# A change to a kernel

A Trainium2 kernel in Tile for eight cores. Each change is traced through the code before it is run; then its result is given, and at the end why.

## The inputs

From the reference program:

~~~python
D_MODEL = 1024
BATCH = 1
SEQ = 256
DEPTH = 1
SB_HEAD_DIM = 64
SB_WIDTH = D_MODEL
SB_HEADS = SB_WIDTH // SB_HEAD_DIM
QUERY_BLOCK = 128
ML_HEADS = 4
ML_WIDTH = D_MODEL
ML_HEAD_DIM = ML_WIDTH // ML_HEADS
ML_CHUNK = 64
CONV_WIDTH = 4
N_EXPERTS = 32
TOP_K = 4
D_FF = D_MODEL
SWIGLU_LIMIT = 7.0
SWIGLU_ALPHA = 1.702
MOE_BLOCK = 128
N_MOD = 6
EPS = 1e-6
IN_SPLIT = (SB_WIDTH, SB_WIDTH, SB_WIDTH, 2 * ML_WIDTH, ML_WIDTH, ML_WIDTH, ML_HEADS, ML_HEADS, D_MODEL, D_MODEL)
N_IN = 3 * SB_WIDTH + 4 * ML_WIDTH + 2 * ML_HEADS + 2 * D_MODEL
kernel_name = "hybrid_stickbreak_mlstm_moe_adaln"
_drawn_inputs = setup_float32
def setup_float32(seed: int = 0) -> dict:
    key = jax.random.key(0)
    ks = jax.random.split(key, 24)
    f32 = jnp.float32
    nrm = lambda k, shape, s: jax.random.normal(k, shape, f32) * s
    return {
        "x": nrm(ks[0], (BATCH, SEQ, D_MODEL), 1.0),
        "c": nrm(ks[1], (BATCH, D_MODEL), 1.0),
        "ada_w": nrm(ks[2], (DEPTH, D_MODEL, N_MOD * D_MODEL), 0.2 * D_MODEL ** -0.5),
        "ada_b": nrm(ks[3], (DEPTH, N_MOD * D_MODEL), 0.02),
        "norm1_g": 1.0 + nrm(ks[4], (DEPTH, D_MODEL), 0.02),
        "w_in": nrm(ks[5], (DEPTH, D_MODEL, N_IN), D_MODEL ** -0.5),
        "conv_w": nrm(ks[6], (DEPTH, CONV_WIDTH, 2 * ML_WIDTH), CONV_WIDTH ** -0.5),
        "conv_b": nrm(ks[7], (DEPTH, 2 * ML_WIDTH), 0.02),
        "ml_b_i": nrm(ks[8], (DEPTH, ML_HEADS), 0.1),
        "ml_b_f": jnp.broadcast_to(jnp.linspace(3.0, 6.0, ML_HEADS, dtype=f32), (DEPTH, ML_HEADS))
                   + nrm(ks[9], (DEPTH, ML_HEADS), 0.1),
        "ml_norm_g": 1.0 + nrm(ks[10], (DEPTH, ML_WIDTH), 0.02),
        "w_branch_a": nrm(ks[11], (DEPTH, SB_WIDTH, D_MODEL), SB_WIDTH ** -0.5),
        "w_branch_b": nrm(ks[12], (DEPTH, ML_WIDTH, D_MODEL), ML_WIDTH ** -0.5),
        "w_out": nrm(ks[13], (DEPTH, D_MODEL, D_MODEL), D_MODEL ** -0.5),
        "norm2_g": 1.0 + nrm(ks[14], (DEPTH, D_MODEL), 0.02),
        "router_w": nrm(ks[15], (DEPTH, D_MODEL, N_EXPERTS), D_MODEL ** -0.5),
        "router_b": nrm(ks[16], (DEPTH, N_EXPERTS), 0.01),
        "expert_w1": nrm(ks[17], (DEPTH, N_EXPERTS, D_MODEL, 2 * D_FF), D_MODEL ** -0.5),
        "expert_b1": nrm(ks[18], (DEPTH, N_EXPERTS, 2 * D_FF), 0.01),
        "expert_w2": nrm(ks[19], (DEPTH, N_EXPERTS, D_FF, D_MODEL), D_FF ** -0.5),
        "expert_b2": nrm(ks[20], (DEPTH, N_EXPERTS, D_MODEL), 0.01),
        "final_g": 1.0 + nrm(ks[21], (D_MODEL,), 0.02),
    }
def setup_float32(seed=0):
    import zlib
    import numpy as np
    out = dict(_drawn_inputs(seed))
    spreads = {}
    factors = {'ada_b': 3.565,
     'norm1_g': 8.0,
     'conv_w': 3.561,
     'conv_b': 200.0,
     'ml_b_i': 200.0,
     'ml_b_f': 3.798,
     'ml_norm_g': 8.0,
     'norm2_g': 8.0,
     'router_b': 8.0,
     'expert_b1': 31.096,
     'expert_b2': 64.0,
     'final_g': 20.906}
    for name, (base, spread) in spreads.items():
        noise = np.random.default_rng([zlib.crc32(name.encode()), seed]).standard_normal(out[name].shape)
        drawn = base * np.exp(spread * noise) if base else spread * noise
        out[name] = jnp.asarray(drawn.astype(out[name].dtype))
    for name, factor in factors.items():
        out[name] = (out[name] * factor).astype(out[name].dtype)
    return out
def setup_inputs():
    return {k: jnp.asarray(v).astype(jnp.bfloat16) for k, v in setup_float32(0).items()}
~~~

## The kernel

This version passes the check below. Parts that the changes do not touch are left out, as marked.

~~~python
from concourse import mybir
import concourse.bass as bass
BF = mybir.dt.bfloat16
F = mybir.dt.float32
ALU = mybir.AluOpType
ACTF = mybir.ActivationFunctionType
# ... lines 7 to 13 stand in the diff
        "ada_w": (None, None, ax),
        "expert_w1": (None, ax, None, None),
# ... lines 16 to 33 stand in the diff
    psp = tc.psum_pool(name="ps", bufs=8)
    with sbp as sb, ringp as ring, wkp as wk, psp as ps:
        nps = [0]
        def bank(name, dt=F, n=512, parts=128):
            return ps.tile([parts, n], dt, name=name, tag="bank")
        def t(name, shape, dt=F, tag=None):
            return sb.tile(shape, dt, name=name, tag=tag or name)
        def slot(name, shape, dt=BF):
            return ring.tile(shape, dt, name=name, tag="ring")
        x2v = ins["x"][0]
        xt = t("xt", [128, 2, 1024], BF, "s1")
# ... lines 45 to 51 stand in the diff
            w = slot(f"adaw{j}", [128, 4, 768])
            S.dma_start(out=w[:], in_=ins["ada_w"][0, j * 512:(j + 1) * 512].rearrange("(k p) f -> p k f", p=128))
            adaw.append(w)
        S.dma_start(out=rows[48:56, :], in_=ins["norm1_g"][0, :].rearrange("(k p) -> k p", p=128))
        S.dma_start(out=rows[56:64, :], in_=ins["norm2_g"][0, :].rearrange("(k p) -> k p", p=128))
        for j in range(2):
# ... lines 58 to 99 stand in the diff
        S.dma_start(out=rb[:], in_=ins["router_b"][0:1, :])
        xo = t("xo", [128, 256], BF)
# ... lines 102 to 130 stand in the diff
            eng.memset(z[:], val)
            return z
        def asel(out, in_, pattern, op, fill, base, cm):
            P.affine_select(out=out, in_=in_, pattern=pattern, compare_op=op, fill=fill, base=base, channel_multiplier=cm)
        onesb = memset(V, "onesb", [128, 128], BF, 1.0)
        onesf = memset(V, "onesf", [128, 256], F, 1.0)
        identb = t("identb", [128, 128], BF)
        asel(identb[:], onesb[:], [[-1, 128]], ALU.is_equal, 0.0, 0, 1)
        identf = t("identf", [128, 128], F)
        V.tensor_copy(identf[:], identb[:])
        negone = memset(V, "negone", [128, 128], F, -1.0)
        ntri = t("ntri", [128, 128], F)
        asel(ntri[:], negone[:], [[-1, 128]], ALU.is_ge, 0.0, 0, 1)
        zer = memset(V, "zer", [128, 128], BF, 0.0)
        negm = t("negm", [128, 128], BF)
        asel(negm[:], zer[:], [[1, 128]], ALU.is_gt, -1e30, 0, -1)
        incm = t("incm", [128, 128], F)
        asel(incm[:], onesf[:, 0:128], [[1, 128]], ALU.is_ge, 0.0, 0, -1)
        strl = t("strl", [128, 128], BF)
        asel(strl[:], onesb[:], [[1, 128]], ALU.is_gt, 0.0, 0, -1)
        bones = memset(V, "bones", [128, 32, 4], F, 1.0 / 1024)
        asel(bones[:], bones[:], [[-4, 32], [0, 4]], ALU.is_ge, 0.0, 0, 1)
        asel(bones[:], bones[:], [[4, 32], [0, 4]], ALU.is_ge, 0.0, 3, -1)
        sel8 = t("sel8", [8, 2, 32, 4], F)
        V.memset(sel8[:], 1.0)
        asel(sel8[:], sel8[:], [[-1, 2], [0, 32], [-2, 4]], ALU.is_equal, 0.0, 0, 1)
# ... lines 157 to 176 stand in the diff
        V.tensor_scalar(sc[:], thc[:], 0.5, 0.5, op0=ALU.mult, op1=ALU.add)
        V.tensor_tensor(sc[:], sc[:], cc, op=ALU.mult)
        chl = t("chl", [128, 8, 2], BF)
        V.tensor_copy(chl[:, :, 0], sc[:])
        V.tensor_tensor(chl[:, :, 1], sc[:], chl[:, :, 0], op=ALU.subtract)
        mps = bank("mps")
# ... lines 183 to 186 left out
        V.tensor_reduce(mymod[:], mps[:, 0:12].rearrange("p (j h) -> p j h", h=2), axis=mybir.AxisListType.X, op=ALU.add)
        modg = t("modg", [128, 8, 6])
        with tc.collective(replica_groups=G8, shared_outs=[modg[:]], sems=1) as co:
            (r,) = co.sems
            inc = co.remote_dma_broadcast_einops(modg[:], mymod[:], remote_sem=r, repeat="R p f -> S p R f")
# ... lines 192 to 198 stand in the diff
        rst = t("rst", [128, 2])
        P.tensor_tensor(rst[:], ms[:], nhalf[:, 0:2], op=ALU.pow)
        rbp = bank("rbp")
        for b in range(2):
            dg = wk.tile([128, 128], F, name="dg")
            V.tensor_scalar(dg[:], identf[:], rst[:, b:b + 1], None, op0=ALU.mult)
            T.matmul(rbp[:, b * 128:(b + 1) * 128], onesf[:, 0:128], dg[:], start=True, stop=True)
        rbs = t("rbs", [128, 256])
        A.copy(rbs[:], rbp[:, 0:256])
        for k4 in range(2):
            xp = bank("xp", BF, 1024)
            for k in range(4):
                for b in range(2):
                    T.transpose(xp[:, k * 256 + b * 128:k * 256 + b * 128 + 128], xt[:, b, (k4 * 4 + k) * 128:(k4 * 4 + k + 1) * 128], identb[:])
            V.tensor_tensor(xnT[:, k4 * 4:k4 * 4 + 4, :], xp[:].rearrange("p (k t) -> p k t", k=4), rbs[:].unsqueeze(1).broadcast_to([128, 4, 256]), op=ALU.mult)
        mod = t("mod", [128, 48])
        V.tensor_tensor(mod[:], modg[:].rearrange("p r f -> p (r f)"), cols[:, 0:48], op=ALU.add)
        A1 = t("A1", [128, 8])
        V.scalar_tensor_tensor(A1[:], mod[:, 8:16], 1.0, cols[:, 48:56], op0=ALU.add, op1=ALU.mult)
        hh = t("hh", [128, 8, 256], BF, "s3")
        hl = t("hl", [128, 8, 256], BF, "s2")
# ... lines 220 to 383 stand in the diff
        mrow = t("mrow", [8, 256])
        V.tensor_scalar(mrow[:, 0:128], mrp[0:8, 0:128], 0.5, None, op0=ALU.mult)
        V.tensor_copy(mrow[:, 128:256], mrp[0:8, 128:256])
        for j in range(2):
# ... lines 388 to 394 stand in the diff
        T.matmul(gqp[:, 256:512], sel4[:].rearrange("k a b -> k (a b)"), fgr[:], start=True, stop=True)
        gq = t("gq", [128, 512])
# ... lines 397 to 405 stand in the diff
        V.tensor_tensor(rwh[:, :, 32:64], rwf[:], rwh[:, :, 0:32], op=ALU.subtract)
        rbf = t("rbf", [1, 32])
        rbps = bank("rbps")
# ... lines 409 to 444 stand in the diff
            T.matmul(sp_[:, 0:1], bones[:].rearrange("p a b -> p (a b)"), s1[:], start=True, stop=True)
            me = t(name + "m", [128, 1])
            V.tensor_scalar(me[:], sp_[:, 0:1], EPS, None, op0=ALU.add)
            rr = t(name + "r", [128, 1])
            P.tensor_tensor(rr[:], me[:], nhalf[:, 0:1], op=ALU.pow)
            return rr
        rr = rms_scale(x2[:], "n2")
        x2n = t("x2n", [128, 256], BF)
        V.tensor_scalar(x2n[:], x2[:], rr[:], None, op0=ALU.mult)
        X2 = t("X2", [128, 2, 1024], BF, "s2")
        Wall = t("Wall", [128, 2, 32])
        with tc.collective(replica_groups=G8, shared_outs=[X2[:]], sems=1, stream="x2") as co:
            (r,) = co.sems
            inc = co.remote_dma_broadcast_einops(X2[:], x2n[:], remote_sem=r, repeat="R (u b q) f -> S (R u) b (q f)", sizes=dict(b=2, q=4, u=16))
            co.wait_inc(r, inc, acquire=[X2[:]])
# ... lines 460 to 485 left out
        with tc.collective(replica_groups=G8, shared_outs=[Wall[:]], sems=1, stream="x2") as co:
            (r,) = co.sems
            inc = co.remote_dma_broadcast_einops(Wall[:], Wt[:], remote_sem=r, repeat="R (u b) e -> S (R u) b e", sizes=dict(b=2, u=16))
            co.wait_inc(r, inc, acquire=[Wall[:]])
# ... lines 490 to 498 left out
        V.scalar_tensor_tensor(pm[:, 0], mk_[:, 0], -1000.0, pp[:, 0:4], op0=ALU.mult, op1=ALU.add)
        V.scalar_tensor_tensor(pm[:, 1], mk_[:, 1], -1000.0, pp[:, 0:4], op0=ALU.mult, op1=ALU.add)
        V.tensor_tensor(pm[:, 1], pm[:, 1], mk_[:, 0], op=ALU.add)
        Sm = t("Sm", [128, 2, 4, CAP], BF)
        for b in range(2):
            V.tensor_tensor(Sm[:, b], iot[:].unsqueeze(1).broadcast_to([128, 4, CAP]), pm[:, b].unsqueeze(2).broadcast_to([128, 4, CAP]), op=ALU.is_equal)
        hg = t("hg", [128, 8, 4 * CAP], BF, "s3")
        for k in range(8):
            g_ = bank("g_")
            for b in range(2):
                T.matmul(g_[:, 0:4 * CAP], X2[:, b, k * 128:(k + 1) * 128], Sm[:, b].rearrange("p e n -> p (e n)"), start=(b == 0), stop=(b == 1))
            if k % 2:
                A.activation(hg[:, k, :], g_[:, 0:4 * CAP], ACTF.Identity, scale=A2[:, k:k + 1], bias=mod[:, 24 + k:25 + k])
            else:
# ... lines 513 to 523 stand in the diff
                T.transpose(sp2[:, e * 128:(e + 1) * 128], SW[:, b, e].rearrange("p d n -> p (d n)"), identb[:])
            V.tensor_copy(SWT[:, b].rearrange("p e t -> p (e t)"), sp2[:, 0:512])
        wtp = bank("wtp")
        for b in range(2):
            T.transpose(wtp[0:4, b * 128:(b + 1) * 128], Wo[:, b, :], identf[:])
# ... lines 529 to 532 left out
        acc = [[bank(f"acc{b}{j}") for j in range(2)] for b in range(2)]
        for b in range(2):
            for j in range(2):
                T.matmul(acc[b][j][:], WT4[:, b, :], b2[:, j * 512:(j + 1) * 512], start=True, stop=False, skip_group_check=True)
        for e in range(4):
            act = wk.tile([128, 8, CAP], BF, name="act")
            xe = hg[:, :, e * CAP:(e + 1) * CAP]
            for c in range(4):
                w = w1c[e, c]
                gl = bank("gl")
                for g in range(2):
                    for j in range(2):
                        dst = gl[:, (g * 2 + j) * CAP:(g * 2 + j + 1) * CAP]
# ... lines 546 to 557 left out
            yt = bank("yt")
            for k in range(8):
                for j in range(2):
                    T.matmul(yt[j * 64:j * 64 + CAP, :], act[:, k, :], w2c[e, k // 4][:, k % 4, j * 512:(j + 1) * 512], start=(k == 0), stop=(k == 7), skip_group_check=True)
            ys = wk.tile([128, 512], BF, name="ys")
            A.copy(ys[:], yt[:])
            for b in range(2):
                for j in range(2):
                    T.matmul(acc[b][j][:], SWT[j * 64:j * 64 + CAP, b, e, :], ys[j * 64:j * 64 + CAP, :], start=False, stop=(e == 3), skip_group_check=True)
        ymo = t("ymo", [128, 2, 1024], BF, "s1")
        for b in range(2):
            for j in range(2):
                if j:
# ... lines 571 to 585 stand in the diff
            co.wait_inc(r, inc, acquire=[fall[:]])
        S.dma_start(out=outs[0][0].flatten().rearrange("(r p f) -> p r f", r=8, p=128), in_=fall[:])
~~~

## The check

Each version is built for the chip and then run in the instruction-level simulator with its race detector on. The run must end, and the outputs must be finite and agree with the reference within bounds. A version can fail by a data race, a semaphore race, a deadlock, NaN or inf, wrong values, a read of memory that it has not written, or a refusal by the build. The simulator fills memory that was never written with NaN and refuses most reads of bytes that still belong to an earlier tile. Tile gives a tile its slot at its first write; tiles of one tag take their slots in the order in which the code first writes them, while other ready work may be reordered; a deadlock over slots is found when the kernel is built.

## Change 1, to the kernel above

~~~diff
--- before.py
+++ after.py
@@ -7,7 +7,8 @@
 G8 = [list(range(8))]
 EPS = 1e-6
 CAP = 64
-NRING = 12
+DEPTH = 3
+NRING = 14
 def input_shard_spec():
     ax = ("core_a", "core_b", "hbm")
     return {
@@ -16,18 +17,17 @@
         "expert_w2": (None, ax, None, None),
         "expert_b1": (None, ax, None),
         "expert_b2": (None, ax, None),
-        "w_out": (None, ax, None),
-        "w_branch_a": (None, None, ax),
-        "w_branch_b": (None, None, ax),
-        "ml_norm_g": (None, ax),
+        "w_out": (None, ("core_a", "core_b"), None),
+        "ml_norm_g": (None, ("core_a", "core_b")),
     }
 def kernel(tc, ins, outs):
     nc = tc.nc
     V, A, P, T, S = nc.vector, nc.scalar, nc.gpsimd, nc.tensor, nc.sync
-    pid = S.partition_id()
-    pidv = V.partition_id()
+    pida = nc.partition_id()
+    pid = pida
     hd = pid // 2
-    hv = pidv // 2
+    up = pid % 2
+    hv, pidv = hd, pid
     sbp = tc.sbuf_pool(name="sb", bufs=1)
     ringp = tc.sbuf_pool(name="ring", bufs=NRING)
     wkp = tc.sbuf_pool(name="wk", bufs=2)
@@ -45,7 +45,7 @@
         S.dma_start(out=xt[:], in_=x2v.rearrange("(b p) d -> p b d", p=128))
         rows = t("rows", [96, 128], BF)
         P.memset(rows[:], 0.0)
-        S.dma_start(out=rows[85:93, :], in_=ins["c"][0, :].rearrange("(k p) -> k p", p=128))
+        S.dma_start(out=rows[86:94, :], in_=ins["c"][0, :].rearrange("(k p) -> k p", p=128))
         S.dma_start(out=rows[0:48, :], in_=ins["ada_b"][0, :].rearrange("(k p) -> k p", p=128))
         adaw = []
         for j in range(2):
@@ -58,42 +58,40 @@
             S.dma_start(out=rows[64 + 8 * j:72 + 8 * j, :], in_=ins["conv_w"][0, :, bass.ds(hd * 256 + j * 1024, 256)].rearrange("t (c p) -> t c p", p=128))
         for j in range(2):
             S.dma_start(out=rows[80 + 2 * j:82 + 2 * j, :], in_=ins["conv_b"][0, bass.ds(hd * 256 + j * 1024, 256)].rearrange("(c p) -> c p", p=128))
-        S.dma_start(out=rows[84:85, :], in_=ins["ml_norm_g"][0:1, :])
+        S.dma_start(out=rows[84:86, :], in_=ins["ml_norm_g"][0, :].rearrange("(k p) -> k p", p=128))
         win = ins["w_in"][0].rearrange("(k p) f -> p k f", p=128)
+        SYNC = mybir.DependencyInfo(mybir.DependencyClass.Sync, mybir.DependencyReason.DATA)
+        dmas = []
+        def big(dst, src):
+            d = S.dma_start(out=dst, in_=src)
+            if len(dmas) >= DEPTH:
+                tc.add_manual_dep(d.ins, dmas[-DEPTH].ins.name, SYNC, reason="throttle")
+            dmas.append(d)
+            return d
         xnT = slot("xnT", [128, 8, 256], F)
-        po = pid * 128
-        WA = slot("WA", [128, 8, 512])
-        WB = slot("WB", [128, 8, 512])
-        WC = slot("WC", [128, 8, 512])
+        WQ = slot("WQ", [128, 8, 512])
+        WV = slot("WV", [128, 8, 512])
+        WX = slot("WX", [128, 8, 512])
         WD = slot("WD", [128, 4096])
-        wq, wkk, wo = WA[:, :, 0:128], WA[:, :, 128:256], WA[:, :, 384:512]
-        wmq, wmk = WB[:, :, 0:256], WB[:, :, 256:512]
-        wga, wgb = WC[:, :, 256:384], WC[:, :, 384:512]
-        wvs, wvm = WA[:, :, 256:384], WC[:, :, 0:256]
-        wba = WD[:, 0:1024].rearrange("p (k f) -> p k f", k=8)
-        wbb = WD[:, 1024:2048].rearrange("p (k f) -> p k f", k=8)
-        wout, wo2 = WD[:, 2048:3072], WD[:, 3072:4096]
         yall = slot("yall", [128, 8, 2, 256])
-        def wload(dst, off, n):
-            S.dma_start(out=dst, in_=win[:, :, bass.ds(off, n)])
-        wload(wq, po, 128)
-        wload(wkk, po + 1024, 128)
+        wq, wkk = WQ[:, :, 0:256], WQ[:, :, 256:512]
+        wv, wg = WV[:, :, 0:256], WV[:, :, 256:512]
+        wx, wo = WX[:, :, 0:256], WX[:, :, 256:512]
+        wout, wo2 = WD[:, 0:2048].rearrange("p (c f) -> p c f", c=2), WD[:, 2048:4096].rearrange("p (c f) -> p c f", c=2)
+        def wload(dst, off):
+            for j in range(2):
+                big(dst[:, 4 * j:4 * j + 4, :], win[:, 4 * j:4 * j + 4, bass.ds(off, 256)])
+        u3 = hd * 256 + up * 3072
+        wload(wq, u3)
+        wload(wkk, u3 + 1024)
         wif = t("wif", [128, 8, 8], BF)
-        wload(wif[:], 7168, 8)
+        S.dma_start(out=wif[:], in_=win[:, :, 7168:7176])
         bif = t("bif", [33, 4], BF)
         S.dma_start(out=bif[0:1, :], in_=ins["ml_b_i"][0:1, :])
         S.dma_start(out=bif[32:33, :], in_=ins["ml_b_f"][0:1, :])
-        wload(wvs, po + 2048, 128)
-        wload(wmq, hd * 256 + 3072, 256)
-        wload(wmk, hd * 256 + 4096, 256)
-        wload(wvm[:, :, 0:128], po + 5120, 128)
-        wload(wvm[:, :, 128:256], hd * 512 + 5248 - po, 128)
-        wload(wo, po + 6144, 128)
-        wload(wga, po + 7176, 128)
-        wload(wgb, po + 8200, 128)
-        S.dma_start(out=wba, in_=ins["w_branch_a"][0].rearrange("(k p) f -> p k f", p=128))
-        S.dma_start(out=wbb, in_=ins["w_branch_b"][0].rearrange("(k p) f -> p k f", p=128))
-        S.dma_start(out=wout, in_=ins["w_out"][0])
+        wload(wv, u3 + 2048)
+        wload(wg, hd * 256 + up * 1024 + 7176)
+        big(wout, ins["w_out"][0].rearrange("(c p) f -> p c f", p=128))
         rw = t("rw", [128, 8, 32], BF)
         S.dma_start(out=rw[:], in_=ins["router_w"][0].rearrange("(k p) e -> p k e", p=128))
         rb = t("rb", [1, 32], BF)
@@ -102,29 +100,22 @@
         S.dma_start(out=xo[:], in_=x2v[bass.ds(pid * 32, 32), :].rearrange("t (q f) -> (t q) f", q=4))
         fgr = t("fgr", [4, 256], BF)
         S.dma_start(out=fgr[:], in_=ins["final_g"][:].rearrange("(q f) -> q f", q=4))
-        b1 = t("b1", [4, 2048], BF)
-        S.dma_start(out=b1[:], in_=ins["expert_b1"][0])
+        b1 = t("b1", [128, 2048], BF)
+        P.memset(b1[:], 0.0)
+        S.dma_start(out=b1[0:4, :], in_=ins["expert_b1"][0])
         b2 = t("b2", [4, 1024], BF)
-        last_small = S.dma_start(out=b2[:], in_=ins["expert_b2"][0])
-        w1c, w2c, dmas = {}, {}, []
-        SYNC = mybir.DependencyInfo(mybir.DependencyClass.Sync, mybir.DependencyReason.DATA)
-        def chunk(dst, src):
-            d = S.dma_start(out=dst, in_=src)
-            if len(dmas) >= 4:
-                tc.add_manual_dep(d.ins, dmas[-4].ins.name, SYNC, reason="throttle")
-            else:
-                tc.add_manual_dep(d.ins, last_small.ins.name, SYNC, reason="throttle")
-            dmas.append(d)
+        S.dma_start(out=b2[:], in_=ins["expert_b2"][0])
+        w1c, w2c = {}, {}
         def load_expert(e):
             for c in range(4):
                 w = ring.tile([128, 8, 2, 256], BF, name=f"w1_{e}_{c}", tag="ring")
                 for g in range(2):
-                    chunk(w[:, :, g, :], ins["expert_w1"][0, e].rearrange("(k p) (g c f) -> g c p k f", p=128, g=2, c=4)[g, c])
+                    big(w[:, :, g, :], ins["expert_w1"][0, e].rearrange("(k p) (g c f) -> g c p k f", p=128, g=2, c=4)[g, c])
                 w1c[e, c] = w
             for c in range(2):
                 w = ring.tile([128, 4, 1024], BF, name=f"w2_{e}_{c}", tag="ring")
                 for g in range(2):
-                    chunk(w[:, 2 * g:2 * g + 2, :], ins["expert_w2"][0, e].rearrange("(c k p) f -> c p k f", p=128, c=4)[2 * c + g])
+                    big(w[:, 2 * g:2 * g + 2, :], ins["expert_w2"][0, e].rearrange("(c k p) f -> c p k f", p=128, c=4)[2 * c + g])
                 w2c[e, c] = w
         def memset(eng, name, shape, dt, val):
             z = t(name, shape, dt)
@@ -157,20 +148,20 @@
         sel4 = t("sel4", [4, 32, 4], BF)
         V.memset(sel4[:], 1.0)
         asel(sel4[:], sel4[:], [[0, 32], [-1, 4]], ALU.is_equal, 0.0, 0, 1)
-        selr = t("selr", [8, 8, 128], F)
+        selr = t("selr", [8, 8, 128], F, "s5")
         V.memset(selr[:], 1.0)
         asel(selr[:], selr[:], [[-1, 8], [0, 128]], ALU.is_equal, 0.0, 0, 1)
-        e4 = t("e4", [4, 4, CAP], BF)
+        e4 = t("e4", [128, 4, CAP], BF)
         V.memset(e4[:], 1.0)
         asel(e4[:], e4[:], [[-1, 4], [0, CAP]], ALU.is_equal, 0.0, 0, 1)
         iot = t("iot", [128, CAP], F)
         P.iota(iot[:], pattern=[[1, CAP]], base=-1000, channel_multiplier=0, allow_small_or_imprecise_dtypes=True)
-        nhalf = memset(V, "nhalf", [128, 256], F, -0.5)
+        nhalf = memset(V, "nhalf", [128, 2], F, -0.5)
         cps = bank("cps", BF, 1024)
         T.transpose(cps[:, 0:96], rows[:], identb[0:96, 0:96])
         cols = t("cols", [128, 96])
         V.tensor_copy(cols[:], cps[:, 0:96])
-        cc = cols[:, 85:93]
+        cc = cols[:, 86:94]
         thc = t("thc", [128, 8])
         A.activation(thc[:], cc, ACTF.Tanh, scale=0.5)
         sc = t("sc", [128, 8])
@@ -192,7 +183,7 @@
             co.wait_inc(r, inc, acquire=[modg[:]])
         ssq = t("ssq", [128, 2])
         for b in range(2):
-            sq = wk.tile([128, 1024], BF, name="sq")
+            sq = t(f"sq{b}", [128, 1024], BF, f"g{b}")
             A.activation(sq[:], xt[:, b, :], ACTF.Square, accum_out=ssq[:, b:b + 1])
         ms = t("ms", [128, 2])
         V.tensor_scalar(ms[:], ssq[:], 1.0 / 1024, EPS, op0=ALU.mult, op1=ALU.add)
@@ -220,164 +211,187 @@
         for k in range(8):
             A.activation(hh[:, k, :], xnT[:, k, :], ACTF.Identity, scale=A1[:, k:k + 1], bias=mod[:, k:k + 1])
             h3 = wk.tile([128, 256], F, name="h3")
-            P.tensor_scalar(h3[:], xnT[:, k, :], A1[:, k:k + 1], mod[:, k:k + 1], op0=ALU.mult, op1=ALU.add)
-            V.tensor_tensor(hl[:, k, :], h3[:], hh[:, k, :], op=ALU.subtract)
-        def projT(dst, w, lo=False):
+            V.scalar_tensor_tensor(h3[:], xnT[:, k, :], A1[:, k:k + 1], hh[:, k, :], op0=ALU.mult, op1=ALU.subtract)
+            (P if k % 2 else V).tensor_scalar(hl[:, k, :], h3[:], mod[:, k:k + 1], None, op0=ALU.add)
+        def projT(dst, w, c, lo=False):
             n = 16 if lo else 8
             for i in range(n):
                 k = i // 2 if lo else i
                 hx = hl if (lo and i % 2) else hh
-                T.matmul(dst, w[:, k, :], hx[:, k, :], start=(i == 0), stop=(i == n - 1))
-        qk = bank("qk")
-        projT(qk[:, 0:256], wq, True)
-        projT(qk[:, 256:512], wkk, True)
-        q3 = t("q3", [128, 256])
-        k3 = t("k3", [128, 256])
-        A.mul(q3[:], qk[:, 0:256], 0.125)
-        V.tensor_copy(k3[:], qk[:, 256:512])
-        wsel = memset(V, "wsel", [128, 8, 33], BF, 0.0)
-        V.tensor_copy(wsel[:, :, 0:1], wif[:, :, bass.ds(hv, 1)])
-        V.tensor_copy(wsel[:, :, 32:33], wif[:, :, bass.ds(hv + 4, 1)])
-        gps = bank("gps")
-        for k in range(8):
-            T.matmul(gps[0:33, 0:256], wsel[:, k, :], hh[:, k, :], start=(k == 0), stop=(k == 7))
-        zt = []
-        for hx in range(2):
-            z = bank(f"z{hx}")
-            sl = slice(hx * 64, hx * 64 + 64)
-            T.matmul(z[:, 0:256], k3[sl, 0:128], q3[sl, 0:256], start=True, stop=False, skip_group_check=True)
-            T.matmul(z[:, 256:384], k3[sl, 128:256], q3[sl, 128:256], start=False, stop=False, skip_group_check=True)
-            zt.append(z)
-        for hx in range(2):
-            z = zt[hx]
-            T.matmul(z[:, 0:128], identb[:], negm[:], start=False, stop=False, skip_group_check=True)
-            T.matmul(z[:, 256:384], identb[:], negm[:], start=False, stop=False, skip_group_check=True)
-        spz = t("spz", [128, 2, 384])
-        for hx in range(2):
-            A.activation(spz[:, hx, :], zt[hx][:, 0:384], ACTF.Softplus)
-        bff = t("bff", [33, 2])
-        V.tensor_scalar(bff[32:33, 0:1], bif[32:33, bass.ds(hv, 1)], -1.0, None, op0=ALU.mult)
-        V.tensor_copy(bff[0:1, 0:1], bif[0:1, bass.ds(hv, 1)])
-        spf = t("spf", [1, 256])
-        A.activation(spf[:], gps[32:33, 0:256], ACTF.Softplus, scale=-1.0, bias=bff[32:33, 0:1])
-        for hx in range(2):
-            z = zt[hx]
-            T.matmul(z[:, 0:256], ntri[:], spz[:, hx, 0:256], start=False, stop=False, skip_group_check=True)
-            T.matmul(z[:, 128:256], negone[:], spz[:, hx, 256:384], start=False, stop=False, skip_group_check=True)
-            T.matmul(z[:, 256:384], ntri[:], spz[:, hx, 256:384], start=False, stop=True, skip_group_check=True)
-        aT = t("aT", [128, 2, 384], BF)
-        for hx in range(2):
-            A.activation(aT[:, hx, :], zt[hx][:, 0:384], ACTF.Exp)
-        vps = bank("vps")
-        for b in range(2):
+                T.matmul(dst, w[:, k, c * 128:(c + 1) * 128], hx[:, k, :], start=(i == 0), stop=(i == n - 1))
+        def projV(dst):
+            for b in range(2):
+                for k in range(8):
+                    T.matmul(dst[:, b * 256:(b + 1) * 256], hh[:, k, b * 128:(b + 1) * 128], wv[:, k, :], start=(k == 0), stop=(k == 7))
+        yab = t("yab", [128, 2, 256], BF)
+        vsb = t("vsb", [128, 2, 256], BF)
+        wdiag = t("wdiag", [128, 20, 128], BF, "s6")
+        for i in range(20):
+            P.tensor_scalar(wdiag[:, i, :], identb[:], cols[:, 64 + i:65 + i], None, op0=ALU.mult)
+        def attention():
+            A.dma_start(out=wx, in_=ins["w_branch_a"][0, :, bass.ds(hd * 256, 256)].rearrange("(k p) f -> p k f", p=128))
+            vps = bank("vps")
+            for c in range(2):
+                qk = bank(f"qk{c}")
+                projT(qk[:, 0:256], wq, c, True)
+                projT(qk[:, 256:512], wkk, c, True)
+                q3 = t(f"q3{c}", [128, 256], F, f"b{c}")
+                k3 = t(f"k3{c}", [128, 256], F, f"d{c}")
+                A.mul(q3[:], qk[:, 0:256], 0.125)
+                V.tensor_copy(k3[:], qk[:, 256:512])
+                if c == 0:
+                    projV(vps)
+                    V.tensor_copy(vsb[:].rearrange("p b f -> p (b f)"), vps[:])
+                yp = bank(f"yp{c}")
+                for hx in range(2):
+                    z = bank(f"z{c}{hx}")
+                    sl = slice(hx * 64, hx * 64 + 64)
+                    T.matmul(z[:, 0:256], k3[sl, 0:128], q3[sl, 0:256], start=True, stop=False, skip_group_check=True)
+                    T.matmul(z[:, 256:384], k3[sl, 128:256], q3[sl, 128:256], start=False, stop=False, skip_group_check=True)
+                    T.matmul(z[:, 0:128], identb[:], negm[:], start=False, stop=False, skip_group_check=True)
+                    T.matmul(z[:, 256:384], identb[:], negm[:], start=False, stop=False, skip_group_check=True)
+                    spz = t(f"spz{c}{hx}", [128, 384], F, f"g{2 * c + hx}")
+                    A.activation(spz[:], z[:, 0:384], ACTF.Softplus)
+                    T.matmul(z[:, 0:256], ntri[:], spz[:, 0:256], start=False, stop=False, skip_group_check=True)
+                    T.matmul(z[:, 128:256], negone[:], spz[:, 256:384], start=False, stop=False, skip_group_check=True)
+                    T.matmul(z[:, 256:384], ntri[:], spz[:, 256:384], start=False, stop=True, skip_group_check=True)
+                    zs.append((c, hx, z, yp))
+            for c, hx, z, yp in zs:
+                aT = t(f"aT{c}{hx}", [128, 384], BF, f"a{2 * c + hx}")
+                A.activation(aT[:], z[:, 0:384], ACTF.Exp)
+                sl = slice(hx * 64, hx * 64 + 64)
+                vs = slice(c * 128 + hx * 64, c * 128 + hx * 64 + 64)
+                T.matmul(yp[sl, 0:256], vsb[:, 0, vs], aT[:, 0:256], start=True, stop=False, skip_group_check=True)
+                T.matmul(yp[sl, 128:256], vsb[:, 1, vs], aT[:, 256:384], start=False, stop=True, skip_group_check=True)
+                if hx:
+                    V.tensor_copy(yab[:, c, :], yp[:, 0:256])
+        zs = []
+        def mlstm():
+            A.dma_start(out=wo, in_=win[:, :, bass.ds(hd * 256 + 6144, 256)])
+            A.dma_start(out=wx, in_=ins["w_branch_b"][0, :, bass.ds(hd * 256, 256)].rearrange("(k p) f -> p k f", p=128))
+            wsel = memset(V, "wsel", [128, 8, 33], BF, 0.0)
+            V.tensor_copy(wsel[:, :, 0:1], wif[:, :, bass.ds(hv, 1)])
+            V.tensor_copy(wsel[:, :, 32:33], wif[:, :, bass.ds(hv + 4, 1)])
+            gps = bank("gps")
             for k in range(8):
-                T.matmul(vps[:, b * 128:(b + 1) * 128], hh[:, k, b * 128:(b + 1) * 128], wvs[:, k, :], start=(k == 0), stop=(k == 7))
-        vsb = t("vsb", [128, 2, 128], BF)
-        V.tensor_copy(vsb[:].rearrange("p b f -> p (b f)"), vps[:, 0:256])
-        yp = bank("yp")
-        for hx in range(2):
-            sl = slice(hx * 64, hx * 64 + 64)
-            T.matmul(yp[sl, 0:256], vsb[:, 0, sl], aT[:, hx, 0:256], start=True, stop=False, skip_group_check=True)
-            T.matmul(yp[sl, 128:256], vsb[:, 1, sl], aT[:, hx, 256:384], start=False, stop=True, skip_group_check=True)
-        yab = t("yab", [128, 2, 256], BF)
-        V.tensor_copy(yab[:, 0, :], yp[:, 0:256])
-        nB = t("nB", [1, 256])
-        V.tensor_tensor_scan(nB[:], onesf[0:1, :], spf[:], 0.0, op0=ALU.mult, op1=ALU.add)
-        gr = t("gr", [1, 256])
-        V.scalar_tensor_tensor(gr[:], gps[0:1, 0:256], bff[0:1, 0:1], nB[:], op0=ALU.add, op1=ALU.add)
-        r2 = t("r2", [1, 512])
-        V.tensor_tensor_scan(r2[:, 0:256], gr[:], gr[:], 0.0, op0=ALU.max, op1=ALU.max)
-        em = t("em", [1, 256])
-        V.tensor_tensor(em[:], nB[:], r2[:, 0:256], op=ALU.subtract)
-        V.tensor_scalar(em[:], em[:], 43.0, None, op0=ALU.min)
-        A.activation(r2[:, 256:512], em[:], ACTF.Exp)
-        gcp = bank("gcp")
-        for b in range(2):
-            T.matmul(gcp[:, b:b + 1], gr[0:1, b * 128:(b + 1) * 128], onesf[0:1, 0:1], start=True, stop=True)
-        gc = t("gc", [128, 2])
-        V.tensor_copy(gc[:], gcp[:, 0:2])
-        bcp = bank("bcp")
-        T.matmul(bcp[:], onesf[0:1, 0:128], r2[:], start=True, stop=True)
-        emt = t("emt", [128, 256])
-        A.copy(emt[:], bcp[:, 256:512])
-        dd = t("dd", [128, 384])
-        V.tensor_scalar(dd[:, 0:256], bcp[:, 0:256], gc[:, 0:1], 0.0, op0=ALU.subtract, op1=ALU.max)
-        V.tensor_scalar(dd[:, 256:384], bcp[:, 128:256], gc[:, 1:2], 0.0, op0=ALU.subtract, op1=ALU.max)
-        Wd = t("Wd", [128, 384])
-        A.activation(Wd[:], dd[:], ACTF.Exp, scale=-1.0)
-        P.tensor_tensor(Wd[:, 0:128], Wd[:, 0:128], incm[:], op=ALU.mult)
-        P.tensor_tensor(Wd[:, 256:384], Wd[:, 256:384], incm[:], op=ALU.mult)
-        def conv(w, cw, cb, dst):
-            cp = bank("cp")
+                T.matmul(gps[0:33, 0:256], wsel[:, k, :], hh[:, k, :], start=(k == 0), stop=(k == 7))
+            bff = t("bff", [33, 2])
+            V.tensor_scalar(bff[32:33, 0:1], bif[32:33, bass.ds(hv, 1)], -1.0, None, op0=ALU.mult)
+            V.tensor_copy(bff[0:1, 0:1], bif[0:1, bass.ds(hv, 1)])
+            spf = t("spf", [1, 256])
+            A.activation(spf[:], gps[32:33, 0:256], ACTF.Softplus, scale=-1.0, bias=bff[32:33, 0:1])
+            nB = t("nB", [1, 256])
+            V.tensor_tensor_scan(nB[:], onesf[0:1, :], spf[:], 0.0, op0=ALU.mult, op1=ALU.add)
+            gr = t("gr", [1, 256])
+            V.scalar_tensor_tensor(gr[:], gps[0:1, 0:256], bff[0:1, 0:1], nB[:], op0=ALU.add, op1=ALU.add)
+            mr_ = t("mr_", [1, 256])
+            V.tensor_tensor_scan(mr_[:], gr[:], gr[:], 0.0, op0=ALU.max, op1=ALU.max)
+            em = t("em", [1, 256])
+            V.tensor_tensor(em[:], nB[:], mr_[:], op=ALU.subtract)
+            V.tensor_scalar(em[:], em[:], 43.0, None, op0=ALU.min)
+            bcp = bank("bcp")
+            T.matmul(bcp[:, 0:256], onesf[0:1, 0:128], mr_[:], start=True, stop=True)
+            gcp = bank("gcp")
+            for b in range(2):
+                T.matmul(gcp[:, b:b + 1], gr[0:1, b * 128:(b + 1) * 128], onesf[0:1, 0:1], start=True, stop=True)
+                T.matmul(gcp[:, 2 + b:3 + b], em[0:1, b * 128:(b + 1) * 128], onesf[0:1, 0:1], start=True, stop=True)
+            gc = t("gc", [128, 4])
+            V.tensor_copy(gc[:], gcp[:, 0:4])
+            emt = t("emt", [128, 2])
+            A.activation(emt[:], gc[:, 2:4], ACTF.Exp)
+            dd = t("dd", [128, 384], F, "g1")
+            V.tensor_scalar(dd[:, 0:256], bcp[:, 0:256], gc[:, 0:1], 0.0, op0=ALU.subtract, op1=ALU.max)
+            V.tensor_scalar(dd[:, 256:384], bcp[:, 128:256], gc[:, 1:2], 0.0, op0=ALU.subtract, op1=ALU.max)
+            Wd = t("Wd", [128, 384], F, "g2")
+            A.activation(Wd[:], dd[:], ACTF.Exp, scale=-1.0)
+            P.tensor_tensor(Wd[:, 0:128], Wd[:, 0:128], incm[:], op=ALU.mult)
+            P.tensor_tensor(Wd[:, 256:384], Wd[:, 256:384], incm[:], op=ALU.mult)
+            qks = []
+            for n_, (w, c0) in enumerate(((wq, 0), (wkk, 8))):
+                cp = bank(f"cp{n_}")
+                for c in range(2):
+                    projT(cp[:, c * 256:(c + 1) * 256], w, c)
+                cs = t(f"cs{n_}", [128, 2, 256], BF, f"a{n_}")
+                if n_:
+                    V.tensor_copy(cs[:].rearrange("p c t -> p (c t)"), cp[:])
+                else:
+                    A.copy(cs[:].rearrange("p c t -> p (c t)"), cp[:])
+                dst = t(f"mqk{n_}", [128, 2, 256], BF, f"a{2 + n_}")
+                cv = bank(f"cv{n_}")
+                for c in range(2):
+                    o = cv[:, c * 256:(c + 1) * 256]
+                    T.matmul(o, wdiag[:, c0 + 6 + c, :], cs[:, c, :], start=(c == 0), stop=False, skip_group_check=True)
+                    T.matmul(o, wdiag[:, 16 + 2 * n_ + c, :], onesb2[:], start=False, stop=False, skip_group_check=True)
+                    for tap in (2, 1, 0):
+                        d = 3 - tap
+                        T.matmul(o[:, d:256], wdiag[:, c0 + 2 * tap + c, :], cs[:, c, 0:256 - d], start=False, stop=(tap == 0 and c == 1), skip_group_check=True)
+                th = t(f"th{n_}", [128, 512], F, f"g{3 if n_ else 0}")
+                A.activation(th[:], cv[:], ACTF.Tanh, scale=0.5)
+                V.scalar_tensor_tensor(dst[:].rearrange("p c t -> p (c t)"), th[:], 1.0, cv[:], op0=ALU.add, op1=ALU.mult)
+                qks.append(dst)
+            mq, mk = qks
+            vps = bank("vps2")
+            projV(vps)
+            A.copy(vsb[:].rearrange("p b f -> p (b f)"), vps[:])
+            sps = bank("sps")
             for c in range(2):
-                for k in range(8):
-                    T.matmul(cp[:, c * 256:(c + 1) * 256], w[:, k, c * 128:(c + 1) * 128], hh[:, k, :], start=(k == 0), stop=(k == 7))
+                T.matmul(sps[:, 0:256], mk[:, c, 0:128], mq[:, c, :], start=(c == 0), stop=False, skip_group_check=True)
             for c in range(2):
-                src = cp[:, c * 256:(c + 1) * 256]
-                ac = wk.tile([128, 256], F, name="ac")
-                A.activation(ac[:], src, ACTF.Identity, scale=cols[:, cw + 6 + c:cw + 7 + c], bias=cols[:, cb + c:cb + c + 1])
-                for tap in (2, 1, 0):
-                    d = 3 - tap
-                    V.scalar_tensor_tensor(ac[:, d:256], src[:, 0:256 - d], cols[:, cw + 2 * tap + c:cw + 2 * tap + c + 1], ac[:, d:256], op0=ALU.mult, op1=ALU.add)
-                th = wk.tile([128, 256], F, name="thq")
-                A.activation(th[:], ac[:], ACTF.Tanh, scale=0.5)
-                V.scalar_tensor_tensor(dst[:, c, :], th[:], 1.0, ac[:], op0=ALU.add, op1=ALU.mult)
-        mq = t("mq", [128, 2, 256], BF)
-        mk = t("mk", [128, 2, 256], BF)
-        conv(wmq, 64, 80, mq)
-        conv(wmk, 72, 82, mk)
-        vml = t("vml", [128, 2, 256], BF)
-        vp2 = bank("vp2")
-        for b in range(2):
-            for k in range(8):
-                T.matmul(vp2[:, b * 256:(b + 1) * 256], hh[:, k, b * 128:(b + 1) * 128], wvm[:, k, :], start=(k == 0), stop=(k == 7))
-        A.copy(vml[:].rearrange("p b f -> p (b f)"), vp2[:])
-        tho = t("tho", [128, 256])
-        thg = t("thg", [128, 2, 256])
-        op_ = bank("op_")
-        projT(op_[:, 0:256], wo)
-        A.activation(tho[:], op_[:, 0:256], ACTF.Tanh, scale=0.5)
-        sps = bank("sps")
-        for c in range(2):
-            T.matmul(sps[:, 0:256], mk[:, c, 0:128], mq[:, c, :], start=(c == 0), stop=False, skip_group_check=True)
-        for c in range(2):
-            T.matmul(sps[:, 256:384], mk[:, c, 128:256], mq[:, c, 128:256], start=False, stop=(c == 1), skip_group_check=True)
-        ST = t("ST", [128, 384], BF)
-        V.scalar_tensor_tensor(ST[:], sps[:, 0:384], 1.0 / 64, Wd[:], op0=ALU.mult, op1=ALU.mult)
-        nps_ = bank("nps_")
-        dps = bank("dps")
-        T.matmul(dps[:, 0:256], onesb[:], ST[:, 0:256], start=True, stop=False, skip_group_check=True)
-        T.matmul(dps[:, 128:256], onesb[:], ST[:, 256:384], start=False, stop=True, skip_group_check=True)
-        for c in range(2):
-            T.matmul(nps_[:, c * 256:c * 256 + 256], vml[:, 0, c * 128:(c + 1) * 128], ST[:, 0:256], start=(c == 0), stop=False, skip_group_check=True)
-            T.matmul(nps_[:, c * 256 + 128:c * 256 + 256], vml[:, 1, c * 128:(c + 1) * 128], ST[:, 256:384], start=False, stop=(c == 1), skip_group_check=True)
-        nsq = t("nsq", [128, 512], BF)
-        A.activation(nsq[:], nps_[:], ACTF.Square)
+                T.matmul(sps[:, 256:384], mk[:, c, 128:256], mq[:, c, 128:256], start=False, stop=(c == 1), skip_group_check=True)
+            ST = t("ST", [128, 384], BF, "b0")
+            V.scalar_tensor_tensor(ST[:], sps[:, 0:384], 1.0 / 64, Wd[:], op0=ALU.mult, op1=ALU.mult)
+            num = bank("num")
+            dps = bank("dps")
+            for c in range(2):
+                T.matmul(num[:, c * 256:c * 256 + 256], vsb[:, 0, c * 128:(c + 1) * 128], ST[:, 0:256], start=(c == 0), stop=False, skip_group_check=True)
+                T.matmul(num[:, c * 256 + 128:c * 256 + 256], vsb[:, 1, c * 128:(c + 1) * 128], ST[:, 256:384], start=False, stop=(c == 1), skip_group_check=True)
+            T.matmul(dps[:, 0:1], ST[:, 0:128], onesb[:, 0:1], start=True, stop=False, skip_group_check=True)
+            T.matmul(dps[:, 1:2], ST[:, 128:256], onesb[:, 0:1], start=False, stop=False, skip_group_check=True)
+            T.matmul(dps[:, 1:2], ST[:, 256:384], onesb[:, 0:1], start=False, stop=False, skip_group_check=True)
+            nsq = t("nsq", [128, 512], BF, "b1")
+            A.activation(nsq[:], num[:], ACTF.Square)
+            for b in range(2):
+                for c in range(2):
+                    T.matmul(dps[:, 2 + b:3 + b], nsq[:, c * 256 + b * 128:c * 256 + b * 128 + 128], onesq[:, 0:1], start=False, stop=(b == 1 and c == 1), skip_group_check=True)
+            op_ = bank("op_")
+            for c in range(2):
+                projT(op_[:, c * 256:(c + 1) * 256], wo, c)
+            tho = t("tho", [128, 512], F, "g0")
+            A.activation(tho[:], op_[:], ACTF.Tanh, scale=0.5)
+            dab = t("dab", [128, 2])
+            V.tensor_tensor(dab[:], dps[:, 0:2], emt[:], op=ALU.abs_max)
+            dsq = t("dsq", [128, 2])
+            V.scalar_tensor_tensor(dsq[:], dab[:], EPS, dab[:], op0=ALU.mult, op1=ALU.mult)
+            V.tensor_tensor(dsq[:], dps[:, 2:4], dsq[:], op=ALU.add)
+            rh = t("rh", [128, 2])
+            P.tensor_tensor(rh[:], dsq[:], nhalf[:], op=ALU.pow)
+            rhb = bank("rhb")
+            for b in range(2):
+                dg = wk.tile([128, 128], F, name="dg")
+                V.tensor_scalar(dg[:], identf[:], rh[:, b:b + 1], None, op0=ALU.mult)
+                T.matmul(rhb[:, b * 128:(b + 1) * 128], onesf[:, 0:128], dg[:], start=True, stop=True)
+            ngh = t("ngh", [128, 2])
+            V.tensor_scalar(ngh[:], cols[:, 84:86], 0.5, None, op0=ALU.mult)
+            rhs_ = t("rhs_", [128, 256], F, "d0")
+            A.copy(rhs_[:], rhb[:, 0:256])
+            V.scalar_tensor_tensor(tho[:], tho[:], 1.0, num[:], op0=ALU.add, op1=ALU.mult)
+            for c in range(2):
+                V.scalar_tensor_tensor(yab[:, c, :], tho[:, c * 256:(c + 1) * 256], ngh[:, c:c + 1], rhs_[:], op0=ALU.mult, op1=ALU.mult)
         onesq = memset(V, "onesq", [128, 128], BF, 1.0 / 256)
-        ssp = bank("ssp")
-        for c in range(2):
-            T.matmul(ssp[:, 0:256], onesq[:], nsq[:, c * 256:(c + 1) * 256], start=(c == 0), stop=(c == 1))
-        dab = t("dab", [128, 256])
-        A.activation(dab[:], dps[:, 0:256], ACTF.Abs)
-        V.tensor_tensor(dab[:], dab[:], emt[:], op=ALU.max)
-        dsq = t("dsq", [128, 256])
-        V.scalar_tensor_tensor(dsq[:], dab[:], EPS, dab[:], op0=ALU.mult, op1=ALU.mult)
-        V.tensor_tensor(dsq[:], ssp[:, 0:256], dsq[:], op=ALU.add)
-        rh = t("rh", [128, 256])
-        P.tensor_tensor(rh[:], dsq[:], nhalf[:], op=ALU.pow)
-        ngh = t("ngh", [128, 1])
-        V.tensor_scalar(ngh[:], cols[:, 84:85], 0.5, None, op0=ALU.mult)
-        u1 = t("u1", [128, 256])
-        V.scalar_tensor_tensor(u1[:], nps_[:, 0:256], ngh[:], rh[:], op0=ALU.mult, op1=ALU.mult)
-        V.scalar_tensor_tensor(yab[:, 1, :], tho[:], 1.0, u1[:], op0=ALU.add, op1=ALU.mult)
+        onesb2 = memset(V, "onesb2", [128, 256], BF, 1.0)
+        with tc.If(up < 1) as cmp:
+            attention()
+        with cmp.Else():
+            mlstm()
         with tc.collective(replica_groups=G8, shared_outs=[yall[:]], sems=1) as co:
             (r,) = co.sems
             inc = co.remote_dma_broadcast_einops(yall[:], yab[:], remote_sem=r, repeat="R p c f -> S p R c f")
             co.wait_inc(r, inc, acquire=[yall[:]])
         gp = bank("gp")
-        projT(gp[:, 0:256], wga)
-        projT(gp[:, 256:512], wgb)
-        A.activation(thg[:].rearrange("p a b -> p (a b)"), gp[:], ACTF.Tanh, scale=0.5)
+        for c in range(2):
+            projT(gp[:, c * 256:(c + 1) * 256], wg, c)
+        thg = t("thg", [128, 512], F, "g2")
+        A.activation(thg[:], gp[:], ACTF.Tanh, scale=0.5)
         mrp = bank("mrp")
         T.transpose(mrp[0:8, 0:128], mod[:, 16:24], identf[:])
         T.transpose(mrp[0:8, 128:256], mod[:, 40:48], identf[:])
@@ -388,7 +402,7 @@
             gb_ = bank("gb_")
             for k in range(4):
                 T.matmul(gb_[:, k * 128:(k + 1) * 128], selr[:, j * 4 + k, :], mrow[:, 0:128], start=True, stop=True)
-            V.tensor_tensor(wo2[:, j * 512:(j + 1) * 512], gb_[:], wout[:, j * 512:(j + 1) * 512], op=ALU.mult)
+            V.tensor_tensor(wo2[:, :, j * 512:(j + 1) * 512], wout[:, :, j * 512:(j + 1) * 512], gb_[:].unsqueeze(1).broadcast_to([128, 2, 512]), op=ALU.mult)
         gqp = bank("gqp")
         for j in range(2):
             T.matmul(gqp[:, j * 128:(j + 1) * 128], sel8[:, j].rearrange("k a b -> k (a b)"), mrow[:, 128:256], start=True, stop=True)
@@ -397,9 +411,9 @@
         A.copy(gq[:], gqp[:])
         A2 = t("A2", [128, 8])
         V.scalar_tensor_tensor(A2[:], mod[:, 32:40], 1.0, cols[:, 56:64], op0=ALU.add, op1=ALU.mult)
-        rwf = t("rwf", [128, 8, 32])
-        rwh = t("rwh", [128, 8, 64], BF)
-        rw3 = t("rw3", [128, 8, 32])
+        rwf = t("rwf", [128, 8, 32], F, "a1")
+        rwh = t("rwh", [128, 8, 64], BF, "a2")
+        rw3 = t("rw3", [128, 8, 32], F, "a0")
         V.tensor_copy(rw3[:], rw[:])
         V.tensor_tensor(rwf[:], rw3[:], A2[:].unsqueeze(2).broadcast_to([128, 8, 32]), op=ALU.mult)
         V.tensor_copy(rwh[:, :, 0:32], rwf[:])
@@ -409,36 +423,43 @@
         for k in range(8):
             T.matmul(rbps[0:1, 0:32], mod[:, 24 + k:25 + k], rw3[:, k, :], start=(k == 0), stop=(k == 7))
         V.tensor_tensor(rbf[:], rbps[0:1, 0:32], rb[:], op=ALU.add)
+        ysel = t("ysel", [128, 4, 512], BF, "s5")
+        yav = yall[:].rearrange("p (h u) c t -> p h u (c t)", u=2)
+        for i in range(2):
+            V.tensor_copy(ysel[:, 2 * i:2 * i + 2, :], yav[:, 2 * i:2 * i + 2, bass.ds(up, 1), :].rearrange("p h u t -> p (h u) t"))
         mp = bank("mp")
-        for c, w in ((0, wba), (1, wbb)):
+        for c in range(2):
             for k in range(8):
-                T.matmul(mp[:, c * 256:(c + 1) * 256], w[:, k, :], yall[:, k, c, :], start=(k == 0), stop=(k == 7))
-        m2 = t("m2", [128, 2, 256])
+                T.matmul(mp[:, c * 256:(c + 1) * 256], wx[:, k, c * 128:(c + 1) * 128], ysel[:, k // 2, (k % 2) * 256:(k % 2 + 1) * 256], start=(k == 0), stop=(k == 7))
+        mT = t("mT", [128, 2, 256], BF)
         for c in range(2):
-            V.scalar_tensor_tensor(m2[:, c, :], thg[:, c, :], 1.0, mp[:, c * 256:(c + 1) * 256], op0=ALU.add, op1=ALU.mult)
-        mT = t("mT", [128, 256], BF)
-        V.tensor_tensor(mT[:], m2[:, 0, :], m2[:, 1, :], op=ALU.add)
+            V.scalar_tensor_tensor(mT[:, c, :], thg[:, c * 256:(c + 1) * 256], 1.0, mp[:, c * 256:(c + 1) * 256], op0=ALU.add, op1=ALU.mult)
         ymix = t("ymix", [128, 2, 1024], BF, "s1")
-        mTv = mT[:].rearrange("p (t b) -> p b t", b=2)
+        mTv = mT[:].rearrange("p c (t b) -> p c b t", b=2)
         for b in range(2):
             for j in range(2):
                 o_ = bank("o_")
-                T.matmul(o_[:], mTv[:, b, :], wo2[:, j * 512:(j + 1) * 512], start=True, stop=True)
+                for c in range(2):
+                    T.matmul(o_[:], mTv[:, c, b, :], wo2[:, c, j * 512:(j + 1) * 512], start=(c == 0), stop=(c == 1))
                 if j:
                     A.copy(ymix[:, b, 512:1024], o_[:])
                 else:
                     V.tensor_copy(ymix[:, b, 0:512], o_[:])
-        def rscatter(dst, src):
-            with tc.collective(replica_groups=G8, shared_outs=[dst[:]], shared_ins=[src[:]], sems=1) as co:
+        def a2a_sum(name, src):
+            ra = t(name, [128, 8, 256], BF, "s4")
+            with tc.collective(replica_groups=G8, shared_outs=[ra[:]], sems=1) as co:
                 (r,) = co.sems
-                inc = co.remote_dma_broadcast_einops(dst[:], src[:], remote_sem=r, reduce="R (S u) b (q f) -> S (u b q) f", op=ALU.add, sizes=dict(b=2, q=4, f=256))
-                co.wait_inc(r, inc, acquire=[dst[:]], acquire_for_writing=[src[:]])
-        xr = t("xr", [128, 256], BF)
-        rscatter(xr, ymix)
+                inc = co.remote_dma_broadcast_einops(ra[:], src[:], remote_sem=r, rearrange="R (S u) b (q f) -> S (u b q) R f", sizes=dict(b=2, q=4, f=256))
+                co.wait_inc(r, inc, acquire=[ra[:]])
+            sm = bank("sm")
+            for k in range(8):
+                T.matmul(sm[:, 0:256], identb[:], ra[:, k, :], start=(k == 0), stop=(k == 7))
+            return sm
+        xr = a2a_sum("ra1", ymix)
         x2 = t("x2", [128, 256])
-        V.tensor_tensor(x2[:], xr[:], xo[:], op=ALU.add)
+        V.tensor_tensor(x2[:], xr[:, 0:256], xo[:], op=ALU.add)
         def rms_scale(xx, name):
-            sqs = wk.tile([128, 256], F, name="sqs")
+            sqs = t(name + "q", [128, 256], F, "d1")
             s1 = t(name + "s", [128, 1])
             V.tensor_tensor_reduce(sqs[:], xx, xx, 1.0, 0.0, ALU.mult, ALU.add, s1[:])
             sp_ = bank("sp_")
@@ -513,11 +534,11 @@
                 V.tensor_scalar(hg[:, k, :], g_[:, 0:4 * CAP], A2[:, k:k + 1], mod[:, 24 + k:25 + k], op0=ALU.mult, op1=ALU.add)
         Wh = t("Wh", [128, 2, 4])
         V.tensor_scalar(Wh[:], Wo[:], 0.5, None, op0=ALU.mult)
-        SW = t("SW", [128, 2, 4, 2, CAP], BF)
+        SW = t("SW", [128, 2, 4, 2, CAP], BF, "g0")
         for b in range(2):
             for d in range(2):
                 V.tensor_tensor(SW[:, b, :, d, :], Sm[:, b], Wh[:, b].unsqueeze(2).broadcast_to([128, 4, CAP]), op=ALU.mult)
-        SWT = t("SWT", [128, 2, 4, 128], BF)
+        SWT = t("SWT", [128, 2, 4, 128], BF, "g1")
         for b in range(2):
             sp2 = bank("sp2", BF, 1024)
             for e in range(4):
@@ -571,15 +592,14 @@
                     A.copy(ymo[:, b, 512:1024], acc[b][j][:])
                 else:
                     V.tensor_copy(ymo[:, b, 0:512], acc[b][j][:])
-        mr = t("mr", [128, 256], BF)
-        rscatter(mr, ymo)
-        x3 = t("x3", [128, 256])
-        V.tensor_tensor(x3[:], mr[:], gq[:, 0:256], op=ALU.mult)
+        mr = a2a_sum("ra2", ymo)
+        x3 = t("x3", [128, 256], F, "b0")
+        V.tensor_tensor(x3[:], mr[:, 0:256], gq[:, 0:256], op=ALU.mult)
         V.tensor_tensor(x3[:], x3[:], x2[:], op=ALU.add)
         r3 = rms_scale(x3[:], "n3")
         fo = t("fo", [128, 256], BF)
         V.scalar_tensor_tensor(fo[:], x3[:], r3[:], gq[:, 256:512], op0=ALU.mult, op1=ALU.mult)
-        fall = t("fall", [128, 8, 256], BF)
+        fall = t("fall", [128, 8, 256], BF, "s6")
         with tc.collective(replica_groups=G8, shared_outs=[fall[:]], sems=1) as co:
             (r,) = co.sems
             inc = co.remote_dma_broadcast_einops(fall[:], fo[:], remote_sem=r, repeat="R p f -> S p R f")
~~~

### Trace

1. The hunks in order.
   - Head: `NRING` 12→14, `DEPTH = 3`, coarser shards for `w_out` and `ml_norm_g`, `w_branch_*` unsharded, ids from `nc.partition_id()`, new `up`.
   - `rows`: `ml_norm_g` in rows 84:86, `c` in 86:94.
   - Weights: ring slots `WQ`, `WV`, `WX`, `WD`, loads through `big` with a throttle.
   - `b1` widened to [128, 2048] with a memset; expert loads use `big`.
   - Constants: `selr` on tag `s5`, `e4` on 128 partitions, `nhalf` [128, 2]; `sq{b}` on `g{b}`.
   - Mixer: `attention()` and `mlstm()` under `tc.If(up < 1)`/`Else`, with tags `a0..a3`, `b0`, `b1`, `d0`, `d1`, `g0..g3`; `wdiag` on `s6`.
   - After it: `ysel` on `s5`, `wx` and `wo2` in halves, `rwf`/`rwh`/`rw3` on `a*`.
   - `a2a_sum` replaces `rscatter`, with `ra` on `s4` and a PSUM sum; `sqs` on `d1`, `SW`/`SWT` on `g0`/`g1`, `x3` on `b0`, `fall` on `s6`.

2. Rows and columns. Conv weights fill 64..79 and conv bias 80..83. `cols[:, 84:86]` is the norm gain and `cc = cols[:, 86:94]` is `c`. `wdiag` reads columns 64+0 to 64+19 = 83. These agree.

3. Projection offsets. `u3 = hd * 256 + up * 3072`. For `up=0` the offsets are 0, 1024 and 2048 plus `hd*256`. For `up=1` they are 3072, 4096 and 5120, which are the mLSTM q, k and v in `IN_SPLIT`. The gate starts at 7176 or 8200 and `wo` at 6144. A group is 256 columns, so four SB heads per even core. Correct.

4. Ring. Before the expert tiles come `adaw0`, `adaw1`, `WQ`, `WV`, `WD`, `xnT`, `WX` and `yall`: 8 of 14. The calls of `load_expert` are in omitted lines, so their place is not judged. The slots add 2 × 8192 bytes; the whole total cannot be formed with certainty because of omitted tiles.

5. PSUM in `attention()`. First writes run `qk0`, `vps`, `z00`, `z01`, `qk1`, `z10`, `z11`, `yp0`, `yp1`. `qk0` and `vps` are freed by `A.mul`, `V.tensor_copy(k3[:]...)` and the `vsb` copy, provided those copies get their own SBUF slots. Eight banks suffice if the SBUF side moves. That proviso needs the tag lists.

6. PSUM accumulation in `mlstm()`. In `dps` only `dps[:, 0:1]` has `start=True`. The Trainium skill's PSUM page says that this clears the written bits of the whole bank on the quadrants written, so columns 1, 2 and 3 overwrite first and add afterwards. Column 1 gets two matmuls, columns 2 and 3 two each over `c`. `cv` and `num` follow the same pattern with `start=(c == 0)` on one matmul. Sound.

7. mLSTM arithmetic. `gcp[:, 2 + b:3 + b]` puts `em` on partitions by time, matching `dps[:, 0:2]`. `abs_max` with a positive `emt` gives max(|den|, emt). `rhb` broadcasts `rh` back through `diag(rh)`. Each VectorE instruction has one PSUM tensor: `dps` with `emt`, `num` with `tho`, `cv` with `th`. Legal as to the PSUM operands, and consistent.

8. Tags on the single-buffer pool: `sbp = tc.sbuf_pool(name="sb", bufs=1)`, and `t` uses `tag=tag or name`. Each tag holds one live tile. Lists in order of first write:
   - `g0`: `sq0`; `spz00` or `th0` then `tho`; `SW`. Each is finished before the next is needed.
   - `g1`: `sq1`; `spz01` or `dd`; `SWT`. `g2`: `spz10` or `Wd`; `thg`. `g3`: `spz11` or `th1`. Fine.
   - `a0`: `aT00` or `cs0`; `rw3`. `a1`: `aT01` or `cs1`; `rwf`. `a2`: `aT10` or `mqk0`; `rwh`. `a3`: `aT11` or `mqk1`. Fine.
   - `d0`: `k30` or `rhs_`. `d1`: `k31`, `n2q`, `n3q`. Fine.
   - `b0`: `q30` or `ST`; `x3`. Fine.
   - `b1`: `q31` from `t(f"q3{c}", [128, 256], F, f"b{c}")` at c = 1, and `nsq` from `t("nsq", [128, 512], BF, "b1")`.

   Is `b1` used elsewhere as a name with the default tag? Yes: `b1 = t("b1", [128, 2048], BF)` has no tag argument, so its tag is `"b1"` too.

9. Lifetime of the bias tile. It is first written by `P.memset(b1[:], 0.0)` and the DMA of `expert_b1`, long before the `If`. No printed line up to the `If` reads it. It holds the first-layer expert bias, and the only lines that form `gl` besides the loop headers are the omitted lines 546 to 557. `e4`, the selector [expert, CAP] widened alongside it, likewise has no printed reader apart from its own `asel`. The exact read is unseen, but a bias of `gl` can be added only in the expert phase, and `gl` depends on `hg`, hence on `X2`, `x2`, `ymix`, `yall` and `yab`.

10. Following the cycle. On c = 1 of `attention()`, `A.mul(q3[:], qk[:, 0:256], 0.125)` needs the single `b1` slot. That slot is freed only when every accessor of the bias tile is done, the expert matmuls included. Those need `yab`, which is written in the branch by `V.tensor_copy(yab[:, c, :], yp[:, 0:256])`, and for c = 1 that comes after `z10` and `z11`, which read `q31`. So `q31` waits for the bias tile and the bias tile waits for `q31`. In `Else`, `A.activation(nsq[:], num[:], ACTF.Square)` would wait in the same way. Could reordering help by writing `q31` before the bias tile? No: tiles of one tag are first written in code order, and the bias memset comes first. The cycle stands on every schedule.

11. Remaining tags. `s5`: `selr` is last read by the `gb_` matmuls, before `ysel` is written. `s6`: `wdiag` ends in the mixer, long before `fall`. `s1`: `xt`, `ymix`, `ymo`. `s4`: `ra1` is summed into `sm` before `ra2`. The bias `b2` has its own tag, since `f"b{c}"` stops at 1. No second clash.

12. `ysel` picks `up` within each pair of cores. For k = 0, 3, 7 it reads slot k//2 = 0, 1, 3 and half 0, 1, 1, matching features `k*128`. `a2a_sum` places tokens as (u b q), which matches `xo`. Neither adds a fault.

13. Weighing. A certain fault is the reuse of tag `b1` on a one-slot pool: the live bias tile blocks `q31` and `nsq`, while its later readers need the mixer's output. A slot deadlock is found when the kernel is built, ahead of any value or race check. The forecast is a deadlock; the remaining doubt is the omitted lines that read `b1`.

Verdict before the run: it deadlocks (chance of passing: 4 in 100).

### Result

The version deadlocked.

~~~text
concourse.bass_interp.DeadlockException: Deadlock detected!
Tile X2_870 (needed by I-873, InstRemoteDMABroadcastHostgenTriggerAnt from kernel.py::477) is waiting for a slot of tag 's2' of pool 'sb' (bufs=1); all of that tag's slots are held by hl_317.
Tile q31_498 (needed by I-377, BassTileConditionalBlock from kernel.py::382) is waiting for a slot of tag 'b1' of pool 'sb' (bufs=1); all of that tag's slots are held by b1_158.
If the tiles on a line above must be live at the same time, raise bufs= for their tag or give some of them another tag.
Core 0, ins I-736, InstRemoteDMABroadcastHostgenTriggerAnt from kernel.py::386 deadlocked waiting for instruction I-541, InstDMACopy from kernel.py::270 to start in instruction I-736
Core 0, ins I-736, InstRemoteDMABroadcastHostgenTriggerAnt from kernel.py::386 deadlocked waiting for instruction I-388, InstDMACopy from kernel.py::232 to start in instruction I-736
Core 0, ins I-738, InstRemoteDMABroadcastHostgenTriggerAnt from kernel.py::388 deadlocked waiting for instruction I-735, InstTensorScalarPtr from kernel.py::379 to complete in instruction I-738
Core 0, ins I-738, InstRemoteDMABroadcastHostgenTriggerAnt from kernel.py::388 deadlocked waiting for instruction I-540, InstTensorCopy from kernel.py::267 to complete in instruction I-738
Core 0, ins I-738, InstRemoteDMABroadcastHostgenTriggerAnt from kernel.py::388 deadlocked waiting for instruction I-531, InstTensorCopy from kernel.py::267 to complete in instruction I-738
Core 0, ins I-738, InstRemoteDMABroadcastHostgenTriggerAnt from kernel.py::388 deadlocked waiting for instruction I-734, InstTensorScalarPtr from kernel.py::379 to complete in instruction I-738
Core 0, ins I-738, InstRemoteDMABroadcastHostgenTriggerAnt from kernel.py::388 deadlocked waiting for instruction I-736, InstRemoteDMABroadcastHostgenTriggerAnt from kernel.py::386 to complete in instruction I-738
[cut]
~~~

## Why change 1 failed

Another version passed the same check. Against the failing version (the hunks that bear on the fault; 3 others are left out):

~~~diff
--- before.py
+++ after.py
@@ -235,7 +235,7 @@
                 qk = bank(f"qk{c}")
                 projT(qk[:, 0:256], wq, c, True)
                 projT(qk[:, 256:512], wkk, c, True)
-                q3 = t(f"q3{c}", [128, 256], F, f"b{c}")
+                q3 = t(f"q3{c}", [128, 256], F, f"zb{c}")
                 k3 = t(f"k3{c}", [128, 256], F, f"d{c}")
                 A.mul(q3[:], qk[:, 0:256], 0.125)
                 V.tensor_copy(k3[:], qk[:, 256:512])
@@ -348,7 +348,7 @@
             T.matmul(dps[:, 0:1], ST[:, 0:128], onesb[:, 0:1], start=True, stop=False, skip_group_check=True)
             T.matmul(dps[:, 1:2], ST[:, 128:256], onesb[:, 0:1], start=False, stop=False, skip_group_check=True)
             T.matmul(dps[:, 1:2], ST[:, 256:384], onesb[:, 0:1], start=False, stop=False, skip_group_check=True)
-            nsq = t("nsq", [128, 512], BF, "b1")
+            nsq = t("nsq", [128, 512], BF, "zb1")
             A.activation(nsq[:], num[:], ACTF.Square)
             for b in range(2):
                 for c in range(2):
~~~

The message gives the cause: "Tile q31_498 … is waiting for a slot of tag 'b1' … held by b1_158". `sb` has `bufs=1`, and `t` uses `tag=tag or name`. The bias tile `b1 = t("b1", [128, 2048], BF)` therefore already owns tag `b1` when `t(f"q3{c}", [128, 256], F, f"b{c}")` asks for it at c = 1. `t("nsq", [128, 512], BF, "b1")` collides in the other arm.

The bias is written first, by `P.memset(b1[:], 0.0)`. Its reader is likely in the left-out lines of the expert loop, which needs `hg`, then `X2`, then `yab`. `yab` comes out of the `If`, and Tile schedules a conditional as one unit (a rule of the language). So I-377 waits for `b1_158`, whose release needs I-377's output.

The `s2` line is likely a consequence: `hl` is read inside `attention()`, so it cannot be released, and `X2` waits. The passing version keeps both on `s2`.

In the repair, `zb{c}` for `q3` and `"zb1"` for `nsq` break the cycle; this is a cure. The two `"zb0"` renames only keep `q30`, `ST` and `x3` together, since no tile is named `b0`. Replacing `abs_max` does not bear on this deadlock.

On a chip. The build stops while the instructions are being ordered, so no program exists and nothing reaches a chip.

The trace in hindsight. The forecast was right. Steps 8 to 10 decided it: the default tag of `b1`, the live bias and the fixed first-write order; the message confirms holder and waiter. Step 9 placed the bias's reader in left-out lines; the result confirms only that the slot stayed held. Step 10 put the wait on `A.mul`, while the message attributes it to the whole conditional, I-377. Step 11 left out `s2`, which the message prints; that line likely follows from the first, and the passing version still has `hl` and `X2` there. Step 7's "Legal" does not cover `abs_max`, which remains untested, because the build stopped earlier and the repair replaces it; that `abs_max` is at fault is not run.

To carry over. When a change gives tiles hand-made or formatted tags in a pool with `bufs=1` whose default tag is the tile's name, expand every tag and compare it with all tile names. For each match, check whether the older tile's last reader depends on the newer tile.
